# A change to a kernel

A Trainium2 kernel in Tile for eight cores. Each change is traced through the code before it is run; then its result is given, and at the end why.

## The inputs

From the reference program:

~~~python
D_MODEL = 1024
BATCH = 1
SEQ = 2048
DEPTH = 1
D_MIX = D_MODEL
D_CONV = D_MIX // 2
CONV_KERNEL = 31
D_GLA_V = D_MIX - D_CONV
D_GLA_K = D_GLA_V // 2
GLA_HEADS = 4
HEAD_K = D_GLA_K // GLA_HEADS
HEAD_V = D_GLA_V // GLA_HEADS
GATE_RANK = 16
GATE_TAU = 16.0
CHUNK = 64
D_FF = ((8 * D_MODEL + 3 * 256 - 1) // (3 * 256)) * 256
D_IN = 2 * D_CONV + 2 * D_GLA_K + 2 * D_GLA_V + GATE_RANK
EPS = 1e-6
kernel_name = "hybrid_conv_gla_adaln_block"
_drawn_inputs = setup_float32
def setup_float32(seed: int = 0) -> dict:
    key = jax.random.key(0)
    ks = jax.random.split(key, 20)
    f32 = jnp.float32
    def nrm(k, shape, scale):
        return jax.random.normal(k, shape, f32) * scale
    return {
        "x": nrm(ks[0], (BATCH, SEQ, D_MODEL), 1.0),
        "c": nrm(ks[1], (BATCH, D_MODEL), 1.0),
        "w_ada": nrm(ks[2], (DEPTH, D_MODEL, 6 * D_MODEL), D_MODEL ** -0.5),
        "b_ada": nrm(ks[3], (DEPTH, 6 * D_MODEL), 0.02),
        "g_mix": 1.0 + nrm(ks[4], (DEPTH, D_MODEL), 0.02),
        "w_in": nrm(ks[5], (DEPTH, D_MODEL, D_IN), D_MODEL ** -0.5),
        "conv_w": nrm(ks[6], (DEPTH, CONV_KERNEL, D_CONV), CONV_KERNEL ** -0.5),
        "conv_b": nrm(ks[7], (DEPTH, D_CONV), 0.02),
        "ln_g": 1.0 + nrm(ks[8], (DEPTH, D_CONV), 0.02),
        "ln_b": nrm(ks[9], (DEPTH, D_CONV), 0.02),
        "w_a2": nrm(ks[10], (DEPTH, GATE_RANK, D_GLA_K), GATE_RANK ** -0.5),
        "b_a2": nrm(ks[11], (DEPTH, D_GLA_K), 0.02),
        "gla_norm_g": 1.0 + nrm(ks[12], (DEPTH, HEAD_V), 0.02),
        "w_out": nrm(ks[13], (DEPTH, D_MIX, D_MODEL), D_MIX ** -0.5),
        "g_ffn": 1.0 + nrm(ks[14], (DEPTH, D_MODEL), 0.02),
        "w_ffn_in": nrm(ks[15], (DEPTH, D_MODEL, 2 * D_FF), D_MODEL ** -0.5),
        "w_ffn_out": nrm(ks[16], (DEPTH, D_FF, D_MODEL), D_FF ** -0.5),
        "w_ada_final": nrm(ks[17], (D_MODEL, 2 * D_MODEL), D_MODEL ** -0.5),
        "b_ada_final": nrm(ks[18], (2 * D_MODEL,), 0.02),
        "g_final": 1.0 + nrm(ks[19], (D_MODEL,), 0.02),
    }
def setup_float32(seed=0):
    import zlib
    import numpy as np
    out = dict(_drawn_inputs(seed))
    spreads = {}
    factors = {'g_mix': 4.868,
     'conv_b': 48.919,
     'ln_g': 64.0,
     'ln_b': 64.0,
     'b_a2': 8.0,
     'gla_norm_g': 8.0,
     'g_ffn': 15.584,
     'g_final': 9.499,
     'b_ada_final': 3.147}
    for name, (base, spread) in spreads.items():
        noise = np.random.default_rng([zlib.crc32(name.encode()), seed]).standard_normal(out[name].shape)
        drawn = base * np.exp(spread * noise) if base else spread * noise
        out[name] = __import__('jax').numpy.asarray(drawn.astype(out[name].dtype))
    for name, factor in factors.items():
        out[name] = (out[name] * factor).astype(out[name].dtype)
    return out
def setup_inputs():
    return {k: jnp.asarray(v).astype(jnp.bfloat16) for k, v in setup_float32(0).items()}
~~~

## The kernel

This version passes the check below. Parts that the changes do not touch are left out, as marked.

~~~python
import math
import ml_dtypes
import numpy as np
from concourse import bass, mybir
from concourse.libnrt import PhysicalAddress
from concourse.replica_groups import get_dma_mask_from_physical, logical_to_physical_core_id
F32 = mybir.dt.float32
BF = mybir.dt.bfloat16
I32 = mybir.dt.int32
ACT = mybir.ActivationFunctionType
ALU = mybir.AluOpType
ENG = mybir.EngineType
NR = 8
TOK = 256
D = 1024
KC = 8
HALO = 32
W = TOK + HALO
UW = W + 2
ZW = TOK + 28
DFF = 2816
NF = DFF // 128
EPS = 1e-6
O_CV, O_CG, O_Q, O_K, O_V, O_OG, O_A = 0, 512, 1024, 1280, 1536, 2048, 2560
CLAMP = 40.0 * 16.0
CORES = ("core_a", "core_b", "hbm")
SPLIT = 4
def input_shard_spec():
    return {
        "c": (None, CORES),
        "w_ada": (None, CORES, None),
        "w_ada_final": (CORES, None),
    }
def kernel(tc, ins, outs):
    nc = tc.nc
    G = [list(range(NR))]
# ... lines 37 to 40 left out
    cb_np[:, 260:292] = np.tile(np.eye(32), (4, 1))
# ... lines 42 to 46 left out
    for r in range(NR):
        rank_np[r, :, :r] = 1.0
        rank_np[r, :, 8] = 1.0 if r < NR - 1 else 0.0
        for p in range(128):
            if p < 32:
                rank_np[r, p, 12 + p % 4] = 1.0
    rank_d = nc.inline_tensor(rank_np, name="rank_c")
    V, S, P, PE, SP = nc.vector, nc.scalar, nc.gpsimd, nc.tensor, nc.sync
    def after(ins, dep):
        tc.add_manual_dep(ins.ins, dep.ins.name, mybir.DependencyInfo(mybir.DependencyClass.Sync, mybir.DependencyReason.DATA), reason="pace")
    def T(pool, shape, dt, name, **kw):
        return pool.tile(list(shape), dt, name=name, tag=kw.pop("tag", name), **kw)
    with (
        tc.sbuf_pool(name="cst", bufs=1) as cst,
        tc.sbuf_pool(name="wgt", bufs=1) as wgt,
        tc.psum_pool(name="ps", bufs=1) as ps,
        tc.manual_schedule(engines={ENG.PE, ENG.Activation, ENG.DVE, ENG.SP, ENG.Pool}),
    ):
        def PS(shape, dt, tag, name):
            bufs = {"mm": 4, "tp": 2, "oo": 2}[tag]
            return ps.tile(list(shape), dt, name=name, tag=tag, bufs=bufs)
        def rsq(o, v, add, n):
            P.tensor_scalar(v, v, add, None, ALU.add)
            P.tensor_tensor(o, v, mhalf[:, 0:n], ALU.pow)
        bulk = []
        def load(o, i, deep=3, dep=None):
            d = SP.dma_start(out=o, in_=i)
            if dep is not None:
                after(d, dep)
            if len(bulk) >= deep:
                after(d, bulk[-deep])
            bulk.append(d)
        base_cm = tc.sbuf_pool(name="base", bufs=1)
        base = base_cm.__enter__()
        win = T(base, [128, KC, O_A], BF, "win")
        wina = T(base, [128, KC, 128], BF, "wina")
        V.memset(wina[:], 0.0)
        wada = [T(base, [128, 2048], BF, "wada%d" % i, tag="wada", bufs=3) for i in range(3)]
        cwz = T(base, [128, 16, 8], BF, "cwz")
        dgz = T(base, [128, 16, 8, 32], BF, "dgz")
# ... lines 87 to 89 left out
        evB = [T(cst, [36, 512], BF, "evB%d" % i) for i in range(3)]
        front_cm = tc.sbuf_pool(name="front", bufs=1)
        front = front_cm.__enter__()
        cstb = T(cst, [128, 804], BF, "cstb")
        ident, maskb, id32, sel4, selr = cstb[:, 0:128], cstb[:, 132:260], cstb[:, 260:292], cstb[0:36, 128:132], cstb[0:36, 292:804]
        ccol = T(cst, [128, 1], BF, "ccol")
        S.dma_start(out=ccol[:], in_=ins["c"][0, :].unsqueeze(1))
        wadah = [wada[0][:].rearrange("p (j h c) -> p h j c", j=4, h=2)[:, h, :, :] for h in range(2)]
        wadav = [ins["w_ada"][0, :, 0:2048].rearrange("p (j h c) -> p h j c", j=4, h=2)[:, h, :, :] for h in range(2)]
        S.dma_start(out=wadah[0], in_=wadav[0])
# ... lines 100 to 121 left out
        def load_in(c0, c1, k0=0, k1=KC, dep=None):
            load(win[:, k0:k1, c0:c1], wv[:, k0:k1, c0:c1], dep=dep)
        load(wina[:, :, 0:16], wv[:, :, O_A: O_A + 16])
        rk = T(cst, [128, 16], F32, "rk")
        onesf = T(cst, [128, 256], F32, "onesf")
        V.memset(onesf[:], 1.0)
        ss = T(cst, [128, 3], F32, "ss")
        V.memset(ss[:], 1.0)
# ... lines 130 to 132 left out
        V.tensor_copy(cact[:], cf[:].to_broadcast([128, 32]))
        def mod_partial(w, name, dt, pool):
            p = PS([128, 512], F32, "mm", "pm_" + name)
            for j in range(4):
                PE.matmul(p[32 * j: 32 * j + 32, :], lhsT=cact[:], rhs=w[:, 512 * j: 512 * j + 512], start=True, stop=True, tile_position=(0, 32 * j))
            sb = T(pool, [128, 512], dt, "sm_" + name)
            return p, sb
        junk = T(front, [128, D], BF, "junk")
# ... lines 141 to 143 left out
        def x_half(b):
            V.tensor_tensor_reduce(junk2[:, 0:512], xt[:, b, 0:512], xt[:, b, 0:512], 1.0, D * EPS, ALU.mult, ALU.add, ss[:, 2 * b: 2 * b + 1])
            S.activation(junk[:, 0:512], xt[:, b, 512:1024], ACT.Square, accum_out=ssb[:, b:b + 1])
            S.activation(rs[:, 2 * b: 2 * b + 1], ssb[:, b:b + 1], ACT.Sqrt, bias=ss[:, 2 * b: 2 * b + 1])
        evA = T(front, [32, 512], BF, "evA")
        pmA = [PS([128, 256], F32, "mm", "pm_A%d" % h) for h in range(2)]
        smA = T(front, [128, 512], BF, "sm_A")
        def mod_a(h):
            for j in range(4):
                PE.matmul(pmA[h][32 * j: 32 * j + 32, :], lhsT=cact[:], rhs=wadah[h][:, j, :], start=True, stop=True, tile_position=(0, 32 * j))
        def warm_up(n, w=512):
            p = PS([128, w], F32, "mm", "pwarm")
            for _ in range(n):
                PE.matmul(p[:], lhsT=onesm[:], rhs=wada[0][:, 0:w], start=True, stop=True)
        xn = T(front, [128, 2, D], BF, "xn")
        def x_norm(b):
            V.reciprocal(rs[:, 2 * b: 2 * b + 1], rs[:, 2 * b: 2 * b + 1])
            V.tensor_scalar(xn[:, b, :], xt[:, b, :], rs[:, 2 * b: 2 * b + 1], None, ALU.mult)
# ... lines 162 to 172 left out
        load_in(O_V, O_V + 512, 4, 8)
        with tc.collective(replica_groups=G, shared_outs=[evA[:]], sems=1) as cc:
            inc = cc.remote_dma_broadcast_einops(evA[:], smA[0:128:32, :], remote_sem=cc.sems[0], repeat="R p f -> S (R p) f")
            x_norm(0)
# ... lines 177 to 184 left out
        def x_transpose(b):
            for k in range(KC):
                PE.transpose(xT[k // 3][:, k % 3, 128 * b: 128 * b + 128], xn[:, b, 128 * k: 128 * k + 128], ident)
# ... lines 188 to 191 left out
        for cc_ in range(4):
            PE.matmul(mA[:, cc_, :], lhsT=evA[:, 128 * cc_: 128 * cc_ + 128], rhs=sel4[0:32, :], start=True, stop=True)
        x_transpose(0)
        x_norm(1)
# ... lines 196 to 203 left out
        KORD = (0, 1, 3, 2, 4, 6, 7, 5)
        for k in KORD:
            src = xT[k // 3][:, k % 3, :]
            if k // 3 != 1:
                V.tensor_scalar(hT[:, k, HALO:], src, A1[:, k:k + 1], sh1[:, k:k + 1], ALU.mult, ALU.add)
            else:
                S.activation(hT[:, k, HALO:], src, ACT.Identity, bias=sh1[:, k:k + 1], scale=A1[:, k:k + 1])
        V.tensor_scalar(nb2[:], ba2T, -1.0, None, ALU.mult)
        front_cm.__exit__(None, None, None)
        mid_cm = tc.sbuf_pool(name="mid", bufs=1)
        mid = mid_cm.__enter__()
        load_in(O_Q, O_Q + 256)
        def load_conv(h):
            load_in(O_CG + 256 * h, O_CG + 256 * h + 256)
            load_in(O_CV + 256 * h, O_CV + 256 * h + 256)
# ... lines 219 to 231 left out
        for i in range(3):
            src = ins["b_ada_final"][:] if i == 2 else ins["b_ada"][0, 2048 * (i + 1): 2048 * (i + 2)]
            SP.dma_start(out=evB[i][32:36, :], in_=src.rearrange("(a b) -> a b", b=512))
        SP.dma_start(out=gnb[:], in_=ins["gla_norm_g"][0, :].partition_broadcast(128))
# ... lines 236 to 241 left out
        wg, wu = [], []
        def load_ffn(g, pool=wgt, tag="", bufs=3):
            a = T(pool, [128, KC, 256], BF, "wg%d" % g, tag="wg" + tag, bufs=bufs)
            b = T(pool, [128, KC, 256], BF, "wu%d" % g, tag="wu" + tag, bufs=bufs)
            load(a[:], wfi[:, :, g * 256: g * 256 + 256])
            load(b[:], wfi[:, :, DFF + g * 256: DFF + g * 256 + 256])
            wg.append(a)
            wu.append(b)
        def proj_T(col, m, n0, name):
            p = PS([128, W - n0], F32, "mm", name)
            for k in range(KC):
                PE.matmul(p[0:m, :], lhsT=win[:, k, col: col + m], rhs=hT[:, k, n0:], start=k == 0, stop=k == KC - 1)
            return p
        evG = T(mid, [128, NR, 260], BF, "evG")
        ud = [nc.dram_tensor("ud%d" % h, [128, 2 * UW], BF, kind="Internal").ap() for h in range(2)]
# ... lines 257 to 261 left out
        LAG = 3
        def decay_in():
            S.copy(aT[:], pa[0:16, :])
            for hp in range(2):
                PE.matmul(zp[:, hp, :], lhsT=wa2[:, 128 * hp: 128 * hp + 128], rhs=aT[:], start=True, stop=True)
        aT = T(mid, [16, TOK], BF, "aT")
        zp = PS([128, 2, TOK], F32, "mm", "zp")
# ... lines 269 to 280 left out
        C = T(mid, [128, 4, 128], F32, "C")
        for hp in range(2):
            S.activation(sp_[:, hp, :], zp[:, hp, :], ACT.Softplus, bias=nb2[:, hp:hp + 1], scale=-1.0)
            V.tensor_tensor_scan(C[:, 2 * hp: 2 * hp + 2, :].rearrange("p a t -> p (a t)"), onesf[:], sp_[:, hp, :], 0.0, ALU.mult, ALU.add)
        warm = T(mid, [128, 1], F32, "warm")
        S.activation(warm[:], nb2[:, 0:1], ACT.Exp, scale=0.0)
        C4 = C[:].rearrange("p a (i t) -> p (a i) t", t=32)
        Cend = C[:].rearrange("p (h b) t -> p h b t", b=2)[:, :, :, 127]
        dU = T(mid, [128, 4, 128], F32, "dU", tag="f2", bufs=2)
        V.tensor_tensor(dU[:], C[:], C[:, :, 127:128].to_broadcast([128, 4, 128]), ALU.subtract)
        vv = T(mid, [128, 2, 512], BF, "vv")
        def proj_v(b):
            p = PS([128, 512], F32, "mm", "pv")
            for k in range(KC):
                PE.matmul(p[:], lhsT=hT[:, k, HALO + 128 * b: HALO + 128 * b + 128], rhs=win[:, k, O_V: O_V + 512], start=k == 0, stop=k == KC - 1)
            S.copy(vv[:, b, :], p[:])
        def proj_q(hp):
            p = proj_T(O_Q + 128 * hp, 128, HALO, "pq")
            S.activation(qs[:, 2 * hp: 2 * hp + 2, :], p[:].rearrange("p (b t) -> p b t", b=2), ACT.Copy, scale=0.125)
        proj_v(0)
        eU = T(mid, [128, 4, 128], BF, "eU", tag="e1", bufs=2)
        S.activation(eU[:], dU[:], ACT.Exp, scale=1.0 / 16.0)
        dE = T(mid, [128, 2, 2], F32, "dE")
        V.tensor_copy(dE[:, :, 0], Cend[:, :, 0])
        V.tensor_tensor(dE[:, :, 1], Cend[:, :, 1], Cend[:, :, 0], ALU.subtract)
        De = T(mid, [128, 2, 2], F32, "De")
        S.activation(De[:], dE[:], ACT.Exp, scale=-1.0 / 16.0)
# ... lines 308 to 310 left out
        V.tensor_copy(pay[:, 256:258], Cend[:, :, 1])
        V.tensor_tensor(pay[:, 258:260], Cend[:, :, 1], pay[:, 256:258], ALU.subtract)
        Bs = T(mid, [128, 4, 4], F32, "Bs")
        P.memset(Bs[:, 0:4:2, 0:1], 0.0)
        P.tensor_copy(Bs[:, :, 1:4], C[:, :, 31:127:32])
        P.tensor_copy(Bs[:, 1:4:2, 0:1], C[:, 0:4:2, 127:128])
        dI = T(mid, [128, 16, 32], F32, "dI")
        P.tensor_tensor(dI[:], C4, Bs[:].rearrange("p a (i o) -> p (a i) o", o=1).to_broadcast([128, 16, 32]), ALU.subtract)
        dB = T(mid, [128, 4, 128], F32, "dB")
        P.tensor_tensor(dB[:], C[:], Bs[:, :, 0:1].to_broadcast([128, 4, 128]), ALU.subtract)
        dm = T(mid, [128, 16, 32], F32, "dm", tag="f2", bufs=2)
        V.tensor_tensor(dm[:], C4, C4[:, :, 15:16].to_broadcast([128, 16, 32]), ALU.subtract)
        V.tensor_scalar(dm[:], dm[:], CLAMP, -CLAMP, ALU.min, ALU.max)
        proj_v(1)
        em = T(mid, [128, 4, 128], BF, "em", tag="e1", bufs=2)
        ep = T(mid, [128, 4, 128], BF, "ep", tag="e1", bufs=2)
        dmf = dm[:].rearrange("p (a i) t -> p a (i t)", a=4)
        S.activation(em[:], dmf, ACT.Exp, scale=-1.0 / 16.0)
# ... lines 329 to 349 left out
        for i in range(1, 4):
            V.tensor_tensor(dK[:, :, koff[i]: koff[i] + 32 * i], C[:, :, 0: 32 * i], Bs[:, :, i:i + 1].to_broadcast([128, 4, 32 * i]), ALU.subtract)
        proj_q(1)
        smB, smB_done = [], []
        def mod_b(i):
            p, sb = mod_partial(wada[1 + i], "B%d" % i, BF, mid)
            smB_done.append(V.tensor_copy(sb[:], p[:]) if i % 2 else S.copy(sb[:], p[:]))
            smB.append(sb)
        Up = PS([128, 4, 128], F32, "oo", "Up")
        for hp in range(2):
            for b in range(2):
                for h2 in range(2):
                    hd = 2 * hp + h2
                    PE.matmul(Up[64 * h2: 64 * h2 + 64, 2 * hp + b, :], lhsT=kUt[:, 2 * hp + b, 64 * h2: 64 * h2 + 64], rhs=vv[:, b, 128 * hd: 128 * hd + 128], start=True, stop=True)
        U0 = T(mid, [128, 2, 128], F32, "U0")
        V.tensor_copy(U0[:], Up[:].rearrange("p (h b) e -> p h b e", b=2)[:, :, 0, :])
# ... lines 366 to 368 left out
        def taps(eng, g0, n):
            eng.tensor_tensor(dgz[:, g0: g0 + n, :, :].rearrange("p g j c -> p (g j) c"), id32.unsqueeze(1).to_broadcast([128, 8 * n, 32]), cwz[:, g0: g0 + n, :].rearrange("p g j -> p (g j)").unsqueeze(2).to_broadcast([128, 8 * n, 32]), ALU.mult)
        u = T(mid, [128, 4, UW], BF, "u")
        V.memset(u[:, :, W:UW], 0.0)
        Z = T(mid, [128, 16, ZW], BF, "Z")
        Z4 = Z[:].rearrange("p (b q) t -> p q b t", q=4)
        def conv_in(cb):
            pg = proj_T(O_CG + 128 * cb, 128, HALO, "pcg")
            pc = proj_T(O_CV + 128 * cb, 128, HALO, "pcv")
            tg = T(mid, [128, TOK], F32, "tg", bufs=2)
            S.activation(tg[:], pg[:], ACT.Tanh, scale=0.5)
            V.scalar_tensor_tensor(u[:, cb, HALO:W], tg[:], 1.0, pc[:], ALU.add, ALU.mult)
        uh = T(mid, [128, 4, HALO], BF, "uh")
        def z_out(h):
            V.tensor_scalar(uh[:, 2 * h: 2 * h + 2, :], u[:, 2 * h: 2 * h + 2, W - HALO: W], rk[:, 8:9], None, ALU.mult)
            SP.dma_start(out=udh[h][:, :, HALO:], in_=u[:, 2 * h: 2 * h + 2, HALO:])
            for arm in tc.SwitchCoreId([ENG.Pool], n=128):
                me = arm.logical % NR
                chip = [PhysicalAddress.from_phys(logical_to_physical_core_id(arm.logical - me + r, arm.node_id_4), node_id=arm.node_id_4) for r in range(NR)]
                to, of = chip[(me + 1) % NR], chip[me - 1]
                def reach(a):
                    m = 0xFFFF
                    for b in chip:
                        m &= get_dma_mask_from_physical(a.phys, b.phys)
                    return m
                cc.remote_dma(udh[h][:, :, 0:HALO], uh[:, 2 * h: 2 * h + 2, :], remote_sem=cc.sems[2 + h], pid=to.pnc, routing_id=to.rid, dma_engine_mask=reach(arm.pa))
                cc.wait_inc(cc.sems[2 + h], bin(reach(of)).count("1"), acquire=[udh[h][:, :, 0:HALO]])
        def z_in(h):
            uv = ud[h].rearrange("(q c) (b t) -> c q b t", q=4, b=2)
            for s_ in range(4):
                SP.dma_start(out=Z[32 * s_: 32 * s_ + 32, 8 * h: 8 * h + 8, :].rearrange("c (b q) t -> c b q t", q=4), in_=uv[:, :, :, 2 + s_: 2 + s_ + ZW].rearrange("c q b t -> c b q t"))
# ... lines 400 to 412 left out
        def load_wout(k, dep=None):
            load(wout[:, k:k + 2, :], wov[:, k:k + 2, :], dep=dep)
        conv_in(0)
        taps(P, 0, 4)
        eI = T(mid, [128, 4, 128], BF, "eI", tag="e1", bufs=2)
        S.activation(eI[:], dI[:].rearrange("p (a i) t -> p a (i t)", a=4), ACT.Exp, scale=-1.0 / 16.0)
        S.activation(eK[:], dK[:], ACT.Exp, scale=1.0 / 16.0)
# ... lines 420 to 425 left out
        def send_b(ii, sem):
            n = 0
            for i in ii:
                mod_b(i)
            for i in ii:
                n += cc.remote_dma_broadcast_einops(evB[i][0:32, :], smB[i][0:128:32, :], remote_sem=sem, repeat="R p f -> S (R p) f")
            cc.wait_inc(sem, n, acquire=[evB[i][0:32, :] for i in ii])
        send_b((0, 1), cc.sems[1])
        load_in(O_OG, O_OG + 512, 4, 8)
        z_in(0)
        eB = T(mid, [128, 4, 128], BF, "eB", tag="e1", bufs=2)
        S.activation(eB[:], dB[:], ACT.Exp, scale=-1.0 / 16.0)
        V.tensor_tensor(qB[:], qs[:], eB[:], ALU.mult)
# ... lines 439 to 443 left out
        for hp in range(2):
            V.tensor_tensor_scan(Pm[:, hp, :], onesf[:, 0:8], Tm[:, hp, :], 0.0, ALU.mult, ALU.add)
        V.tensor_tensor(Tm[:], Pm[:], Pm[:, :, 7:8].to_broadcast([128, 2, 8]), ALU.subtract)
        Wr = T(mid, [128, 2, 8], F32, "Wr")
        S.activation(Wr[:], Tm[:], ACT.Exp, scale=1.0 / 16.0)
        taps(P, 4, 3)
        taps(P, 7, 3)
        conv_in(2)
        Wm = T(mid, [128, 8, 2], BF, "Wm")
        V.tensor_tensor(Wm[:].rearrange("p r h -> p h r"), Wr[:], rk[:, 0:8].unsqueeze(1).to_broadcast([128, 2, 8]), ALU.mult)
        taps(P, 10, 3)
        taps(P, 13, 3)
        V.tensor_scalar(gnb[:], gnb[:], math.sqrt(128.0), None, ALU.mult)
        conv_in(3)
        z_out(1)
        load_wout(4)
        z_in(1)
        rowf = T(cst, [96, 512], F32, "rowf")
        rowb = T(cst, [96, 512], BF, "rowb")
        rowg = T(cst, [96, 512], BF, "rowg")
        rowd = nc.dram_tensor("rowd", [4, D], BF, kind="Internal").ap()
        gt1 = T(cst, [128, D], BF, "gt1")
        prw = {}
        def rows_in(*ii):
            for i in ii:
                if i != 1:
                    prw[i] = PS([96, 512], F32, "tp", "prw")
                p = prw[i // 2 * 2]
                PE.matmul(p[32 * i: 32 * i + 32, :], lhsT=selr[:, 0:512:16], rhs=evB[i][:], start=True, stop=True, tile_position=(0, 32 * i))
        def row_store(i, src, r, eng=SP):
            eng.dma_start(out=rowd[i, :].rearrange("(a b) -> a b", b=512), in_=src[r: r + 16: 8, :])
        def rows_g():
            P.tensor_tensor(rowg[64:96, :], rowf[64:96, :], gl[64:96, :], ALU.mult)
        sg = T(mid, [128, 2, 512], BF, "sg")
        og_s = T(mid, [128, 2, 512], BF, "og_s", tag="dK")
        pog = {}
        def out_gate(b, k0=0, k1=KC):
            if not k0:
                pog[b] = PS([128, 512], F32, "mm", "pog")
            p = pog[b]
            for k in range(k0, k1):
                PE.matmul(p[:], lhsT=hT[:, k, HALO + 128 * b: HALO + 128 * b + 128], rhs=win[:, k, O_OG: O_OG + 512], start=k == 0, stop=k == KC - 1)
            if k1 < KC:
                return
            S.activation(og_s[:, b, :], p[:], ACT.Silu)
            if not b:
                gate_g(b)
        def gate_g(b):
            P.tensor_tensor(sg[:, b, :].rearrange("p (h e) -> p h e", e=128), og_s[:, b, :].rearrange("p (h e) -> p h e", e=128), gnb[:].unsqueeze(1).to_broadcast([128, 4, 128]), ALU.mult)
        def fold(k, eng=P):
            eng.tensor_tensor(wout[:, k, :], wout[:, k, :], gt1[:], ALU.mult)
        S32 = T(mid, [128, 2, 128], F32, "S32")
        def s32(r):
            for hp in range(2):
                L = evG[:, r, 128 * hp: 128 * hp + 128]
                if r:
                    V.scalar_tensor_tensor(S32[:, hp, :], L, Wm[:, r, hp:hp + 1], S32[:, hp, :], ALU.mult, ALU.add)
                else:
                    V.tensor_scalar(S32[:, hp, :], L, Wm[:, r, hp:hp + 1], None, ALU.mult)
        for r in range(6):
            s32(r)
        out_gate(0, 0, 4)
        rows_in(0, 1)
        S.copy(rowb[0:64, :], prw[0][0:64, :])
        row_store(0, rowb, 0, S)
        out_gate(0, 4, 8)
        SP.dma_start(out=gt1[:], in_=rowd[0, :].partition_broadcast(128))
        load_wout(6)
        load_wout(0)
        load_wout(2)
        wada.append(T(base, [128, 2048], BF, "wada3", tag="wada", bufs=3))
        load(wada[3][:], ins["w_ada_final"][:, :])
        load_ffn(0)
        SP.dma_start(out=gl[80:96:8, :], in_=ins["g_final"][:].rearrange("(a b) -> a b", b=512))
        row_store(1, rowb, 48)
        load_ffn(1)
        load_ffn(2)
        gt2 = T(cst, [128, D], BF, "gt2")
        SP.dma_start(out=gt2[:], in_=rowd[1, :].partition_broadcast(128))
        osum = T(mid, [128, 2, 4], F32, "osum")
        orr = T(mid, [128, 2, 4], F32, "orr")
        yg = T(mid, [128, 2, 512], BF, "yg", tag="C")
        yT = T(cst, [128, KC, TOK], BF, "yT")
        o = [PS([128, 512], F32, "oo", "o%d" % b) for b in range(2)]
        sc = [PS([128, 4, 128], F32, "mm", "sc%d" % h2) for h2 in range(2)]
        for a in range(4):
            for i in range(4):
                c0 = 32 * i
                for h2 in range(2):
                    r0 = 64 * h2
                    PE.matmul(sc[h2][c0: c0 + 32, a, c0: c0 + 32], lhsT=kd[r0: r0 + 64, a, c0: c0 + 32], rhs=qd[r0: r0 + 64, a, c0: c0 + 32], start=True, stop=True, tile_position=(r0, c0))
        for i in range(1, 4):
            for a in range(4):
                c0 = 32 * i
                for h2 in range(2):
                    r0 = 64 * h2
                    PE.matmul(sc[h2][0: c0, a, c0: c0 + 32], lhsT=kI[r0: r0 + 64, a, koff[i]: koff[i] + c0], rhs=qI[r0: r0 + 64, a, c0: c0 + 32], start=True, stop=True, tile_position=(r0, 0))
        for h2 in range(2):
            for i in range(4):
                c0, n = 32 * i, 32 * i + 32
                V.tensor_tensor(At[h2][0:n, :, c0: c0 + 32], sc[h2][0:n, :, c0: c0 + 32], maskb[0:n, c0: c0 + 32].unsqueeze(1).to_broadcast([n, 4, 32]), ALU.mult)
        s32(6)
        for h2 in range(2):
            P.tensor_copy(Sb[64 * h2: 64 * h2 + 64, 0, :, h2, :], S32[64 * h2: 64 * h2 + 64, :, :])
        def state(h2):
            r = slice(64 * h2, 64 * h2 + 64)
            for hp in range(2):
                V.scalar_tensor_tensor(Sb[r, 1, hp, h2, :], S32[r, hp, :], De[r, hp, 0:1], U0[r, hp, :], ALU.mult, ALU.add)
        def gla_norm(b):
            for hd in range(4):
                V.scalar_tensor_tensor(yg[:, b, 128 * hd: 128 * hd + 128], o[b][:, 128 * hd: 128 * hd + 128], orr[:, b, hd:hd + 1], sg[:, b, 128 * hd: 128 * hd + 128], ALU.mult, ALU.mult)
        tpy = {}
        def gla_tp(b):
            tpy[b] = PS([128, 4, 128], BF, "tp", "tpy")
            for hd in range(4):
                PE.transpose(tpy[b][:, hd, :], yg[:, b, 128 * hd: 128 * hd + 128], ident)
        def gla_copy(b):
            (V.tensor_copy if b else S.copy)(yT[:, 4:8, 128 * b: 128 * b + 128], tpy[b][:])
        uc = T(mid, [128, 2, 4, 128], BF, "uc", tag="sp_")
        dc = T(mid, [128, 2, 4, 128], BF, "dc", tag="dI")
        d2 = T(mid, [128, 2, 4, 128], BF, "d2", tag="dB")
        lr = T(mid, [128, 2], F32, "lr")
        lv = T(mid, [128, 2], F32, "lv")
        def conv(b, cb):
            p = PS([128, 128], F32, "mm", "pcv2")
            for j in range(8):
                for q in range(4):
                    PE.matmul(p[32 * q: 32 * q + 32, :], lhsT=dgz[:, 4 * cb + q, j, :], rhs=Z[:, 4 * cb + q, 128 * b + 4 * j: 128 * b + 4 * j + 128], start=j == 0, stop=j == 7, tile_position=(0, 32 * q))
            S.activation(uc[:, b, cb, :], p[:], ACT.Identity, bias=cbT[:, cb:cb + 1])
        def gla_inter(b):
            for hp in range(2):
                PE.matmul(o[b][:, 256 * hp: 256 * hp + 256], lhsT=qB[:, 2 * hp + b, :], rhs=Sb[:, b, hp, :, :].rearrange("p h e -> p (h e)"), start=False, stop=hp == 1)
            for hd in range(4):
                oj = T(mid, [128, 128], BF, "oj", bufs=2)
                S.activation(oj[:], o[b][:, 128 * hd: 128 * hd + 128], ACT.Square, accum_out=osum[:, b, hd:hd + 1])
            rsq(orr[:, b, :], osum[:, b, :], 128.0 * EPS, 4)
        pmean, pr_ = [], []
        def ln_mean(b):
            p = PS([128, 128], F32, "mm", "pmean")
            for cb in range(4):
                PE.matmul(p[:], lhsT=onesm[:], rhs=uc[:, b, cb, :], start=cb == 0, stop=cb == 3)
            pmean.append(p)
        def ln_diff(b):
            p = pmean[b]
            V.tensor_tensor(dc[:, b, :, :], uc[:, b, :, :], p[:].unsqueeze(1).to_broadcast([128, 4, 128]), ALU.subtract)
            S.activation(d2[:, b, :, :], dc[:, b, :, :], ACT.Square)
        def ln_var(b):
            p = PS([128, 1], F32, "mm", "pvar")
            for cb in range(4):
                PE.matmul(p[:], lhsT=d2[:, b, cb, :], rhs=onesm[:, 0:1], start=cb == 0, stop=cb == 3)
            V.tensor_scalar(lv[:, b:b + 1], p[:], EPS, None, ALU.add)
            P.tensor_tensor(lr[:, b:b + 1], lv[:, b:b + 1], mhalf[:, 0:1], ALU.pow)
        def ln_out(b):
            p = PS([128, 128], F32, "mm", "prs")
            dgr = T(mid, [128, 128], F32, "dgr", bufs=2)
            V.tensor_scalar(dgr[:], ident, lr[:, b:b + 1], None, ALU.mult)
            PE.matmul(p[:], lhsT=onesf[:, 0:128], rhs=dgr[:], start=True, stop=True)
            pr_.append(p)
        def ln_act(b):
            p = pr_[b]
            tn = PS([128, 4, 128], F32, "oo", "tn")
            V.tensor_tensor(tn[:], dc[:, b, :, :], p[:].unsqueeze(1).to_broadcast([128, 4, 128]), ALU.mult)
            for cb in range(4):
                S.activation(yT[:, cb, 128 * b: 128 * b + 128], tn[:, cb, :], ACT.Silu, bias=lbT[:, cb:cb + 1], scale=lgT[:, cb:cb + 1])
        pm = {}
        def mix(b, k0, *hh, ks=range(4)):
            for h in hh or range(2):
                if k0:
                    pm[b, h] = PS([128, 512], F32, "mm", "pmix")
                for k in (k0 + i for i in ks):
                    PE.matmul(pm[b, h][:], lhsT=yT[:, k, 128 * b: 128 * b + 128], rhs=wout[:, k, 512 * h: 512 * h + 512], start=k == 4, stop=k == 3)
        out_gate(1, 0, 4)
        for b in range(2):
            conv(b, 0)
            conv(b, 1)
        for b in range(2):
            for hd in range(4):
                PE.matmul(o[b][:, 128 * hd: 128 * hd + 128], lhsT=At[hd % 2][:, 2 * (hd // 2) + b, :], rhs=vv[:, b, 128 * hd: 128 * hd + 128], start=hd == 0, stop=False)
        state(0)
        state(1)
        mB = PS([128, 2, 4, 4], F32, "tp", "mB")
        for i in range(2):
            for cc_ in range(4):
                PE.matmul(mB[:, i, cc_, :], lhsT=evB[i][:, 128 * cc_: 128 * cc_ + 128], rhs=sel4, start=True, stop=True)
        mBs = T(cst, [128, 2, 4, 4], F32, "mBs")
        A2 = T(cst, [128, 8], F32, "A2")
        sh2 = mBs[:, 0, 2:4, :].rearrange("p j c -> p (j c)")
        V.tensor_copy(mBs[:], mB[:].rearrange("p i c j -> p i j c"))
        V.scalar_tensor_tensor(A2[:], mBs[:, 1, 0:2, :].rearrange("p j c -> p (j c)"), 1.0, g32[:, 8:16], ALU.add, ALU.mult)
        fold(4, V)
        fold(5, V)
        gla_inter(0)
        conv(0, 2)
        conv(0, 3)
        fold(6, V)
        gla_inter(1)
        ln_mean(0)
        ln_diff(0)
        gla_norm(0)
        out_gate(1, 4, 8)
        conv(1, 2)
        ln_var(0)
        fold(7, V)
        conv(1, 3)
        gate_g(1)
        gla_tp(0)
        gla_copy(0)
        ln_mean(1)
        ln_out(0)
        fold(3)
        ln_diff(1)
        ln_act(0)
        mix(0, 4, 0)
        fold(0, V)
        fold(1, V)
        fold(2, V)
        send_b((2,), cc.sems[4])
        ccm.__exit__(None, None, None)
        mix(0, 4, 1)
        ln_var(1)
        gla_norm(1)
        mix(0, 0, 0)
        x2 = T(cst, [128, 2, D], F32, "x2")
        ss2 = T(cst, [128, 2, 2], F32, "ss2")
        def resid(b, h):
            hs = slice(512 * h, 512 * h + 512)
            V.tensor_tensor(x2[:, b, hs], pm[b, h][:], xt[:, b, hs], ALU.add)
        def resid_sq(b, h, dve=False):
            hs = slice(512 * h, 512 * h + 512)
            jk = T(cst, [128, 512], BF, "jk", bufs=2)
            if dve:
                V.tensor_tensor_reduce(jk[:], x2[:, b, hs], x2[:, b, hs], 1.0, 0.0, ALU.mult, ALU.add, ss2[:, b, h:h + 1])
            else:
                S.activation(jk[:], x2[:, b, hs], ACT.Square, accum_out=ss2[:, b, h:h + 1])
        gla_tp(1)
        gla_copy(1)
        mix(0, 0, 1)
        ln_out(1)
        resid(0, 0)
        resid_sq(0, 0)
        ln_act(1)
        resid(0, 1)
        resid_sq(0, 1, True)
        mix(1, 4)
        mid_cm.__exit__(None, None, None)
        base_cm.__exit__(None, None, None)
        late_cm = tc.sbuf_pool(name="late", bufs=1, reuse_waits="tile")
        late = late_cm.__enter__()
        for g in range(3, 6):
            load_ffn(g, late, "x")
        wfoA = T(late, [128, 14, D], BF, "wfoA")
        wfoB = T(late, [128, 8, D], BF, "wfoB")
        wfov = ins["w_ffn_out"][0, :, :].rearrange("(k p) n -> p k n", p=128)
        def wrow(r, n):
            return wfoA[:, r:r + n, :] if r < 14 else wfoB[:, r - 14: r - 14 + n, :]
        def load_out(a, b):
            for r in range(a, b, 2):
                load(wrow(r, 2), wfov[:, r:r + 2, :])
        load_out(0, 6)
        h2T = T(late, [128, KC, TOK], BF, "h2T")
        r2 = T(late, [128, 2], F32, "r2")
        v2 = T(late, [128, 2], F32, "v2")
        hn = [T(late, [128, D], BF, "hn%d" % b) for b in range(2)]
        def norm2a(b):
            V.tensor_scalar(v2[:, b:b + 1], ss2[:, b, 0:1], ss2[:, b, 1:2], D * EPS, ALU.add, ALU.add)
            P.tensor_tensor(r2[:, b:b + 1], v2[:, b:b + 1], mhalf[:, 0:1], ALU.pow)
            V.tensor_scalar(hn[b][:, 0:512], x2[:, b, 0:512], r2[:, b:b + 1], None, ALU.mult)
            if b:
                V.tensor_scalar(hn[b][:, 512:1024], x2[:, b, 512:1024], r2[:, b:b + 1], None, ALU.mult)
            else:
                S.activation(hn[b][:, 512:1024], x2[:, b, 512:1024], ACT.Copy, scale=r2[:, b:b + 1])
        KORD2 = (0, 5, 1, 6, 2, 7, 3, 4)
        def norm2b(b):
            tph = [PS([128, 5, 128], BF, "tp", "tph%d" % i) for i in range(2)]
            for k in range(KC):
                PE.transpose(tph[k // 5][:, k % 5, :], hn[b][:, 128 * k: 128 * k + 128], ident)
            for k in KORD2:
                src, dst = tph[k // 5][:, k % 5, :], h2T[:, k, 128 * b: 128 * b + 128]
                if k < 5:
                    V.tensor_scalar(dst, src, A2[:, k:k + 1], sh2[:, k:k + 1], ALU.mult, ALU.add)
                else:
                    S.activation(dst, src, ACT.Identity, bias=sh2[:, k:k + 1], scale=A2[:, k:k + 1])
        at = T(late, [128, NF, TOK], BF, "at")
        def ffn(f, t0, t1):
            g, c0, n = f // 2, 128 * (f % 2), t1 - t0
            pg = PS([128, n], F32, "mm", "pg")
            pu = PS([128, n], F32, "mm", "pu")
            for i, k in enumerate(KORD2):
                PE.matmul(pg[:], lhsT=wg[g][:, k, c0: c0 + 128], rhs=h2T[:, k, t0:t1], start=i == 0, stop=i == KC - 1)
            for k in range(KC):
                PE.matmul(pu[:], lhsT=wu[g][:, k, c0: c0 + 128], rhs=h2T[:, k, t0:t1], start=k == 0, stop=k == KC - 1)
            sl = T(late, [128, TOK], F32, "sl", bufs=3)
            S.activation(sl[:, 0:n], pg[:], ACT.Silu)
            V.tensor_tensor(at[:, f, t0:t1], sl[:, 0:n], pu[:], ALU.mult)
        norm2a(0)
        mix(1, 0, 0)
        resid(1, 0)
        mix(1, 0, 1, ks=(0, 1))
        norm2b(0)
        resid_sq(1, 0)
        mix(1, 0, 1, ks=(2, 3))
        resid(1, 1)
        resid_sq(1, 1, True)
        norm2a(1)
        ffn(0, 0, 128)
        ffn(1, 0, 128)
        ffn(2, 0, 128)
        norm2b(1)
        ffn(3, 0, 128)
        for f in range(SPLIT):
            ffn(f, 128, 256)
        rows_in(2)
        S.copy(rowb[64:96, :], prw[2][64:96, :])
        S.activation(rowf[64:96, :], prw[2][64:96, :], ACT.Copy, bias=32.0, scale=32.0)
        rows_g()
        row_store(2, rowb, 64)
        row_store(3, rowg, 80)
        load_ffn(6)
        load_out(6, 10)
        load_ffn(7)
        load_out(10, 14)
        load_ffn(8)
        load_ffn(9, late, "x")
        load_out(14, 18)
        load_ffn(10, late, "x")
        load_out(18, 22)
        folds = {}
        for f0, n, a, z in ((6, 6, 0, 8), (12, 6, 8, 15), (18, 4, 15, 22)):
            for i, r in enumerate(range(a, z)):
                folds.setdefault(f0 + i * n // (z - a), []).append(r)
        PIECES = ((0, 64), (64, 64), (128, 32), (160, 32), (192, 32), (224, 32))
        xres = []
        for t0, n in PIECES:
            w = 8 * n
            xr_ = T(late, [128, w], F32, "xres%d" % t0)
            for q in range(128 // n):
                SP.dma_start(out=xr_[n * q: n * q + n, :], in_=x2[t0 % 128: t0 % 128 + n, t0 // 128, w * q: w * q + w])
            xres.append(xr_)
        gfs, shs = {}, {}
        for nq in (2, 4):
            n, w = 128 // nq, D // nq
            gfs[nq] = T(late, [128, w], BF, "gfs%d" % nq)
            shs[nq] = T(late, [128, w], BF, "shs%d" % nq)
            for i, dst in ((3, gfs[nq]), (2, shs[nq])):
                SP.dma_start(out=dst[:], in_=rowd[i, :].rearrange("(q w) -> q w", w=w).unsqueeze(1).to_broadcast([nq, n, w]))
        rsel = {2: T(late, [128, 128], BF, "rsel2"), 4: T(late, [128, 128], BF, "rsel4")}
        rself = T(late, [128, 128], F32, "rself")
        sshl = [T(late, [128, 2], BF, "sshl%d" % i) for i in range(len(PIECES) - 1)]
        xlast = [T(late, [128, 256], BF, "xlast%d" % i) for i in range(2)]
        def last_layouts():
            for i in range(2):
                P.tensor_tensor(rsel[2][:, 64 * i: 64 * i + 64], ident[:, 0:64], ident[:, 64:128], ALU.add)
            P.tensor_copy(rsel[4][:].rearrange("p (a c) -> p a c", c=32), id32.unsqueeze(1).to_broadcast([128, 4, 32]))
            P.tensor_copy(rself[:], rsel[4][:])
            P.tensor_copy(xlast[0][:], xres[-1][:])
            P.tensor_tensor(xlast[1][:], xres[-1][:], xlast[0][:], ALU.subtract)
        for f in range(SPLIT, NF):
            ffn(f, 0, TOK)
            if f == 10:
                last_layouts()
            for r in folds.get(f, []):
                V.tensor_tensor(wrow(r, 1), wrow(r, 1), gt2[:].unsqueeze(1), ALU.mult)
        lands = [T(late, [128, NR, 8 * n], BF, "land%d" % i) if i < 4 else T(late, [128, NR, 256], BF, "land%d" % i, tag="wgx" if i == 4 else "wux", bufs=3) for i, (_, n) in enumerate(PIECES)]
        def send(cc, i, src):
            for arm in tc.SwitchCoreId([ENG.Pool], n=128):
                me = arm.logical % NR
                if me:
                    dst = PhysicalAddress.from_phys(logical_to_physical_core_id(arm.logical - me, arm.node_id_4), node_id=arm.node_id_4)
                    cc.remote_dma(lands[i][:, me, :], src, remote_sem=cc.sems[i], pid=dst.pnc, routing_id=dst.rid, dma_engine_mask=get_dma_mask_from_physical(arm.pa.phys, dst.phys))
        def store(cc):
            for arm in tc.SwitchCoreId([ENG.Pool, ENG.SP], n=128):
                if arm.logical % NR:
                    continue
                tot = 0
                for r in range(1, NR):
                    s = PhysicalAddress.from_phys(logical_to_physical_core_id(arm.logical + r, arm.node_id_4), node_id=arm.node_id_4)
                    tot += bin(get_dma_mask_from_physical(s.phys, arm.pa.phys)).count("1")
                for i, (t0, n) in enumerate(PIECES):
                    land, w = lands[i], 8 * n
                    cc.wait_inc(cc.sems[i], tot, acquire=[land[:, 1:, :]])
                    for q in range(128 // n):
                        SP.dma_start(out=out[0, :, q * w: q * w + w].rearrange("(r t) d -> t r d", r=NR)[t0: t0 + n, :, :], in_=land[n * q: n * q + n, :, :])
        r3 = {}
        def finish_piece(i):
            nq = 128 // PIECES[i][1]
            r3[i] = T(late, [128, 1], F32, "r3_%d" % i)
            pss = PS([128, 1], F32, "tp", "pss")
            if i == len(PIECES) - 1:
                PE.matmul(pss[:], lhsT=rself[:], rhs=ss3[i][:], start=True, stop=True)
            else:
                for j in range(2):
                    PE.matmul(pss[:], lhsT=rsel[nq][:], rhs=sshl[i][:, j:j + 1], start=not j, stop=j == 1)
            S.activation(r3[i][:], pss[:], ACT.Sqrt, bias=deps[:])
            V.reciprocal(r3[i][:], r3[i][:])
        def send_piece(cc, i):
            nq = 128 // PIECES[i][1]
            yo = lands[i][:, 0, :]
            V.scalar_tensor_tensor(yo, xres[i][:], r3[i][:], shs[nq][:], ALU.mult, ALU.add)
            send(cc, i, yo)
        ss3 = [T(late, [128, 1], F32, "ss3_%d" % i) for i in range(len(PIECES))]
        with tc.collective(replica_groups=G, shared_outs=[l[:, 1:, :] for l in lands], sems=len(PIECES)) as cc:
            cc.wait_entry_barrier(synchronizes=[l[:, 1:, :] for l in lands])
            for i, (t0, n) in enumerate(PIECES):
                w, nq = 8 * n, 128 // n
                x3 = xres[i]
                p = PS([128, w], F32, "mm", "pfo")
                tail = i == len(PIECES) - 1
                if tail:
                    for j in range(2):
                        PE.matmul(p[:], lhsT=ident, rhs=xlast[j][:], start=j == 0, stop=False)
                for f in range(NF):
                    for q in range(nq):
                        PE.matmul(p[n * q: n * q + n, :], lhsT=at[:, f, t0: t0 + n], rhs=wrow(f, 1)[:, 0, w * q: w * q + w], start=f == 0 and not tail, stop=f == NF - 1, tile_position=(0, n * q))
                    if i and f == (6 if n == 64 else 12 if PIECES[i - 1][1] == 64 else 10):
                        finish_piece(i - 1)
                        send_piece(cc, i - 1)
                if not tail:
                    V.tensor_tensor(x3[:], p[:], x3[:], ALU.add)
                y3 = p if tail else x3
                jk = T(cst, [128, 512], BF, "jk", bufs=2)
                S.activation(jk[:, 0:w], y3[:], ACT.Square, accum_out=ss3[i][:])
                if not tail:
                    V.tensor_copy(sshl[i][:, 0:1], ss3[i][:])
                    V.tensor_tensor(sshl[i][:, 1:2], ss3[i][:], sshl[i][:, 0:1], ALU.subtract)
                V.tensor_tensor(x3[:], y3[:], gfs[nq][:], ALU.mult)
            finish_piece(len(PIECES) - 1)
            send_piece(cc, len(PIECES) - 1)
            store(cc)
        late_cm.__exit__(None, None, None)
~~~

## The check

Each version is built for the chip and then run in the instruction-level simulator with its race detector on. The run must end, and the outputs must be finite and agree with the reference within bounds. A version can fail by a data race, a semaphore race, a deadlock, NaN or inf, wrong values, a read of memory that it has not written, or a refusal by the build. The simulator fills memory that was never written with NaN and refuses most reads of bytes that still belong to an earlier tile. Tile gives a tile its slot at its first write; tiles of one tag take their slots in the order in which the code first writes them, while other ready work may be reordered; a deadlock over slots is found when the kernel is built. The race detector takes semaphore waits and drains, with what follows from them, as order. Queue order serves between TensorE's matmuls and transposes, except in the row-tile case below; on another engine it does not order a compute instruction's write after an earlier compute instruction's read, whatever the distance. It also counts as data races, when nothing orders them, two engines on one PSUM bank and 32-partition quadrant, reads included; two matmuls from different row tiles of one tiling mode into one bank and quadrant; and two Pool instructions in which different Q7 cores both read or both write the same 16 partitions, the cores being counted from each operand's start partition. A wait on an engine's compute instruction covers its earlier compute instructions. Most reads of SBUF or PSUM bytes last written under another tensor's name are refused, padding included.

## Change 1, to the kernel above

~~~diff
--- before.py
+++ after.py
@@ -578,6 +578,8 @@
                 S.activation(oj[:], o[b][:, 128 * hd: 128 * hd + 128], ACT.Square, accum_out=osum[:, b, hd:hd + 1])
             rsq(orr[:, b, :], osum[:, b, :], 128.0 * EPS, 4)
         pmean, pr_ = [], []
+        onesr = T(mid, [128, 128], mybir.dt.float32r, "onesr")
+        P.tensor_copy(onesr[:], onesf[:, 0:128])
         def ln_mean(b):
             p = PS([128, 128], F32, "mm", "pmean")
             for cb in range(4):
@@ -595,9 +597,9 @@
             P.tensor_tensor(lr[:, b:b + 1], lv[:, b:b + 1], mhalf[:, 0:1], ALU.pow)
         def ln_out(b):
             p = PS([128, 128], F32, "mm", "prs")
-            dgr = T(mid, [128, 128], F32, "dgr", bufs=2)
+            dgr = T(mid, [128, 128], mybir.dt.float32r, "dgr", bufs=2)
             V.tensor_scalar(dgr[:], ident, lr[:, b:b + 1], None, ALU.mult)
-            PE.matmul(p[:], lhsT=onesf[:, 0:128], rhs=dgr[:], start=True, stop=True)
+            PE.matmul(p[:], lhsT=onesr[:], rhs=dgr[:], start=True, stop=True)
             pr_.append(p)
         def ln_act(b):
             p = pr_[b]
@@ -786,15 +788,12 @@
             shs[nq] = T(late, [128, w], BF, "shs%d" % nq)
             for i, dst in ((3, gfs[nq]), (2, shs[nq])):
                 SP.dma_start(out=dst[:], in_=rowd[i, :].rearrange("(q w) -> q w", w=w).unsqueeze(1).to_broadcast([nq, n, w]))
-        rsel = {2: T(late, [128, 128], BF, "rsel2"), 4: T(late, [128, 128], BF, "rsel4")}
-        rself = T(late, [128, 128], F32, "rself")
-        sshl = [T(late, [128, 2], BF, "sshl%d" % i) for i in range(len(PIECES) - 1)]
+        rsel = {nq: T(late, [128, 128], mybir.dt.float32r, "rsel%d" % nq) for nq in (2, 4)}
         xlast = [T(late, [128, 256], BF, "xlast%d" % i) for i in range(2)]
         def last_layouts():
             for i in range(2):
                 P.tensor_tensor(rsel[2][:, 64 * i: 64 * i + 64], ident[:, 0:64], ident[:, 64:128], ALU.add)
             P.tensor_copy(rsel[4][:].rearrange("p (a c) -> p a c", c=32), id32.unsqueeze(1).to_broadcast([128, 4, 32]))
-            P.tensor_copy(rself[:], rsel[4][:])
             P.tensor_copy(xlast[0][:], xres[-1][:])
             P.tensor_tensor(xlast[1][:], xres[-1][:], xlast[0][:], ALU.subtract)
         for f in range(SPLIT, NF):
@@ -828,11 +827,7 @@
             nq = 128 // PIECES[i][1]
             r3[i] = T(late, [128, 1], F32, "r3_%d" % i)
             pss = PS([128, 1], F32, "tp", "pss")
-            if i == len(PIECES) - 1:
-                PE.matmul(pss[:], lhsT=rself[:], rhs=ss3[i][:], start=True, stop=True)
-            else:
-                for j in range(2):
-                    PE.matmul(pss[:], lhsT=rsel[nq][:], rhs=sshl[i][:, j:j + 1], start=not j, stop=j == 1)
+            PE.matmul(pss[:], lhsT=rsel[nq][:], rhs=ss3[i][:], start=True, stop=True)
             S.activation(r3[i][:], pss[:], ACT.Sqrt, bias=deps[:])
             V.reciprocal(r3[i][:], r3[i][:])
         def send_piece(cc, i):
@@ -840,7 +835,7 @@
             yo = lands[i][:, 0, :]
             V.scalar_tensor_tensor(yo, xres[i][:], r3[i][:], shs[nq][:], ALU.mult, ALU.add)
             send(cc, i, yo)
-        ss3 = [T(late, [128, 1], F32, "ss3_%d" % i) for i in range(len(PIECES))]
+        ss3 = [T(late, [128, 1], mybir.dt.float32r, "ss3_%d" % i) for i in range(len(PIECES))]
         with tc.collective(replica_groups=G, shared_outs=[l[:, 1:, :] for l in lands], sems=len(PIECES)) as cc:
             cc.wait_entry_barrier(synchronizes=[l[:, 1:, :] for l in lands])
             for i, (t0, n) in enumerate(PIECES):
@@ -861,10 +856,8 @@
                     V.tensor_tensor(x3[:], p[:], x3[:], ALU.add)
                 y3 = p if tail else x3
                 jk = T(cst, [128, 512], BF, "jk", bufs=2)
-                S.activation(jk[:, 0:w], y3[:], ACT.Square, accum_out=ss3[i][:])
-                if not tail:
-                    V.tensor_copy(sshl[i][:, 0:1], ss3[i][:])
-                    V.tensor_tensor(sshl[i][:, 1:2], ss3[i][:], sshl[i][:, 0:1], ALU.subtract)
+                with nc.allow_low_precision(reason="partial sums of squares keep 11 mantissa bits, the output 7"):
+                    S.activation(jk[:, 0:w], y3[:], ACT.Square, accum_out=ss3[i][:])
                 V.tensor_tensor(x3[:], y3[:], gfs[nq][:], ALU.mult)
             finish_piece(len(PIECES) - 1)
             send_piece(cc, len(PIECES) - 1)
~~~

### Trace

1. The diff, hunk by hunk.
 - Hunk 1 adds `onesr`, [128,128] float32r, in pool `mid` (512 bytes a partition), and a Pool `tensor_copy` from `onesf[:, 0:128]`.
 - Hunk 2 makes `dgr` float32r (two buffers, same bytes) and uses `onesr` as the stationary operand in `ln_out`.
 - Hunk 3 makes `rsel` float32r for nq 2 and 4, and drops `rself` and `sshl`.
 - Hunk 4 replaces the branch in `finish_piece` by one matmul of `rsel[nq]` and `ss3[i]` into `pss` (tag "tp").
 - Hunk 5 makes the six `ss3` tiles float32r.
 - Hunk 6 wraps the Square with `accum_out` in `nc.allow_low_precision`, and drops the two VectorE writes of `sshl`.

2. Space. `mid` gains 512 bytes. In `late`, `rsel` grows by 2 x 256 bytes, while `rself` frees 512 and `sshl` frees five small tiles. The growth is small and the total cannot be formed with lines left out, so no sum is made.

3. Are the float32r operands written under their own names before they are read? `onesr` is written by Pool and read by TensorE in `ln_out(0)`, far later. `dgr` is written by `V.tensor_scalar(dgr[:], ident, lr[:, b:b + 1], ...)` just before its matmul. `rsel[2]` is written in two column halves, 0 to 63 and 64 to 127. `rsel[4]` is written whole from `id32`, all in `last_layouts()` at f == 10. `ss3[i]` is written by the activation's accumulator. Each read has a full writer under the same name, and Tile orders each pair because they cross engines.

4. Does a matmul mix dtypes? In `ln_out` both operands are float32r. In `finish_piece` both are float32r for every i: nq is 2 for pieces 0 and 1, and 4 for pieces 2 to 5, and both keys exist in `rsel`. Outputs are fp32 in PSUM, over all 128 partitions at start 0, with no tile position. `pss` has one column, so the moving operand has one float32r element per partition. The Skill does not say whether float32r bounds that count, so this stays a residual build risk.

5. Does the selection still compute the same sums? For nq = 2, `rsel[2]` column c holds ones on rows c mod 64 and c mod 64 + 64, which sums the two column halves of one token. For nq = 4 the ones lie 32 rows apart, four of them. The last piece formerly used `rself`, a copy of `rsel[4]`, so the value is the same. Ones are exact in float32r.

6. Is the rounding harmful? The diff states 11 mantissa bits for `ss3`, a relative error near 2^-12 before a square root, so about 2^-13 after. `lr` inside `dgr` takes about 2^-12. The output keeps 7 mantissa bits, so neither reaches the bound. The accumulator's narrower dtype is wrapped by `allow_low_precision`, which covers the only accumulating write of the diff.

7. Which waits went with the removed blocks? The two VectorE writes of `sshl` sat between the Square and `V.tensor_tensor(x3[:], y3[:], gfs[nq][:], ALU.mult)`.
 - For a non-tail piece that multiply overwrites `xres[i]`, which the Square read on ScalarE. Tile tracks this write after read and must now place the wait on the multiply itself.
 - For the tail, y3 is `p` in PSUM, read by the Square and then by VectorE. There were no `sshl` writes in that branch before, and Tile serialises same-bank accesses of two engines within a tensor.
 - The matmul in `finish_piece` now waits on ScalarE rather than VectorE.
 These close by Tile's dependency tracking.

8. Neighbours of the added Pool copy. The statement runs when `ln_mean` is about to be defined, after
 `P.tensor_copy(Sb[64 * h2: 64 * h2 + 64, 0, :, h2, :], S32[64 * h2: 64 * h2 + 64, :, :])`
 for h2 = 0 and 1. The functions between only define work and issue nothing, and `uc`, `dc`, `d2`, `lr` and `lv` are only tile calls. Under the manual schedule Pool's queue holds the Sb copy h2 = 0, the Sb copy h2 = 1, the `onesr` copy, then the `rsq` of `gla_inter(0)`.

9. Which Q7 cores touch which partitions, counted from the operand's start?
 - Sb copy h2 = 0 starts at 0: cores 0 to 3 on partitions 0-63.
 - Sb copy h2 = 1 starts at 64: core 0 on 64-79, core 1 on 80-95, core 2 on 96-111, core 3 on 112-127.
 - `onesr` copy starts at 0 with 128 partitions: core 4 on 64-79, up to core 7 on 112-127.
 The two Sb copies share no partitions. The h2 = 1 copy and the `onesr` copy do: core 0 and core 4 both read and both write 64-79, and the same holds for three more groups.

10. Does a wait separate them? The `onesr` copy reads `onesf`, written by `V.memset(onesf[:], 1.0)` near the start, and writes a fresh tile. Neither depends on `Sb`. The Trainium skill's GPSIMD page states that consecutive Pool instructions are no barrier between Q7 cores: a core begins the next as soon as its own share is done. Cores 4 to 7 have no share of the h2 = 1 copy, so they can start on `onesr` while cores 0 to 3 are still on 64-127. The bytes differ (`S32` and `Sb` against `onesf` and `onesr`), but the check's rule names partitions, not bytes.

11. Was the pair closed in the old order? The next Pool instruction was the `rsq` in `gla_inter(0)`, which reads `osum`. That comes from ScalarE's Square of `o[0]`, from a matmul that reads `Sb[:, 0]`. So that instruction waited through TensorE and ScalarE on the Sb copies. The new copy is put before that chain.

12. Do similar pairs weaken the rule? `gate_g(0)` over 128 partitions precedes the Sb copies, but a long run of score matmuls, masks and `s32(6)` lies between, and the Sb copies wait for that DVE result. No printed line gives a wait covering `gate_g(0)`, so the detector may look at instructions in flight together. The new pair is adjacent with no wait at all, so it meets either reading. Pool copies in `last_layouts` all start at partition 0 and agree on cores.

13. Weighing. Values, names and dtypes hold. The one-column float32r matmul is a possible build refusal without a supporting rule. The adjacent Pool pair matches a counted race and nothing printed orders it. The forecast is a data race at the `onesr` copy against the second `Sb` copy.

Verdict before the run: it fails with a data race (chance of passing: 25 in 100).

### Result

The version passed the check.

## Why change 1 passed

A near version was refused by the build:

~~~text
ValueError: Not accumulating in float32! This might be a precision bug. Fix or silence `with nc.allow_low_precision(reason=...):`
~~~

From that version to this one:

~~~diff
--- before.py
+++ after.py
@@ -857,5 +857,6 @@
                 y3 = p if tail else x3
                 jk = T(cst, [128, 512], BF, "jk", bufs=2)
-                S.activation(jk[:, 0:w], y3[:], ACT.Square, accum_out=ss3[i][:])
+                with nc.allow_low_precision(reason="partial sums of squares keep 11 mantissa bits, the output 7"):
+                    S.activation(jk[:, 0:w], y3[:], ACT.Square, accum_out=ss3[i][:])
                 V.tensor_tensor(x3[:], y3[:], gfs[nq][:], ALU.mult)
             finish_piece(len(PIECES) - 1)
~~~

The easiest place to break is the sum of squares. `ss3` becomes float32r, so `accum_out=ss3[i][:]` no longer accumulates into float32. The near version differs only by lacking `with nc.allow_low_precision(...)` around that `S.activation`, and its build stopped with "Not accumulating in float32!". The rule comes from that message: an accumulator output of `S.activation` that is not float32 is refused unless silenced.

The other operands hold. Both matmuls pair float32r with float32r (`onesr` with `dgr`, `rsel[nq]` with `ss3[i]`). Each tile has a writer of its own name: the Pool copies and adds, `V.tensor_scalar` for `dgr`, and the activation for `ss3`. `rsel` has keys 2 and 4, which cover all six pieces. The multiply into `x3` crosses from ScalarE's read, so Tile supplies its wait.

The Pool copy into `onesr` follows the `Sb` copy starting at 64, with different Q7 cores on 64-127. The printed code shows no wait, and the run reported no race. Likely the builder supplies the order, since Tile is described as generating all semaphores; no run shows that wait.

On a chip. No chip run of this version is shown, and a pass in the simulator leaves that open.

The trace in hindsight. Step 13 went wrong, resting on steps 10 and 12. Its "nothing printed orders it" was taken to mean that nothing orders it, as step 10 had already done in letting cores 4 to 7 start early, though Tile generates the semaphores and none of its waits are printed.

Step 12 met contrary evidence and set it aside with "the detector may look at instructions in flight together". The check takes waits and drains as order, so distance closes nothing. `gate_g(0)` puts cores 4 to 7 on 64-127, and the later `Sb` copy puts cores 0 to 3 there; the passing kernel has that pair with no printed wait.

Step 12 also says that the copies in `last_layouts` "agree on cores" without looking at their predecessor. `rows_g` starts at 64, so core 0 has 64-79, where the next Pool instruction uses core 4. That pair is in the passing kernel too, so either one showed before the run that such a pair need not fail. What protects them is not printed; likely it is a wait from the builder.

Step 6 was right about `allow_low_precision`.

To carry over. When an accumulator output of `S.activation` changes to float32r, check that its instruction stands inside `nc.allow_low_precision`. Before forecasting a Q7-core race from a missing printed wait under Tile, look for the same unordered core pairing in the passing kernel.
